# A change to a kernel

A Trainium2 kernel in raw Bass. Each change is traced through the code before it is run; then its result is given, and at the end why.

## The inputs

From the reference program:

~~~python
D_MODEL = 2048
BATCH = 1
SEQ = 256
DEPTH = 1
N_MIXERS = 2
GM_WIDTH = D_MODEL
GM_GROUPS = 8
GM_GROUP_DIM = GM_WIDTH // GM_GROUPS
GM_CHUNK = 128
NSA_HEAD_DIM = 128
NSA_HEADS = D_MODEL // NSA_HEAD_DIM
NSA_KV_HEADS = 4
NSA_GQA = NSA_HEADS // NSA_KV_HEADS
CMP_LEN = 32
CMP_STRIDE = 16
SEL_BLK = 64
SEL_TOPN = 16
SEL_LOCAL = 2
WINDOW = 512
Q_BLK = 128
FORCE = 1.0e4
NSA_Q_DIM = NSA_HEADS * NSA_HEAD_DIM
NSA_KV_DIM = NSA_KV_HEADS * NSA_HEAD_DIM
NSA_IN_DIM = NSA_Q_DIM + 6 * NSA_KV_DIM + 3 * NSA_HEADS
N_GROUPS = 4
EXP_PER_GROUP = 8
N_EXPERTS = N_GROUPS * EXP_PER_GROUP
TOP_K = 2
D_EXPERT = 512
MOE_BLK = 256
EPS = 1e-6
NEG = -1e30
kernel_name = "hybrid_gmlp_nsa_hmoe"
_drawn_inputs = setup_inputs
def setup_inputs(seed: int = 0) -> dict:
    key = jax.random.key(seed)
    keys = list(jax.random.split(key, 32))
    def nrm(shape, scale):
        return jax.random.normal(keys.pop(), shape, jnp.float32) * scale
    n_a = (DEPTH + N_MIXERS - 1) // N_MIXERS
    n_b = DEPTH // N_MIXERS
    Dh = NSA_HEAD_DIM
    return {
        "x": nrm((BATCH, SEQ, D_MODEL), 1.0),
        "norm_mix": 1.0 + nrm((DEPTH, D_MODEL), 0.02),
        "norm_ffn": 1.0 + nrm((DEPTH, D_MODEL), 0.02),
        "norm_final": 1.0 + nrm((D_MODEL,), 0.02),
        "a_w_in": nrm((n_a, D_MODEL, 2 * GM_WIDTH), D_MODEL ** -0.5),
        "a_ln_g": 1.0 + nrm((n_a, GM_WIDTH), 0.02),
        "a_ln_b": nrm((n_a, GM_WIDTH), 0.02),
        "a_w_s": nrm((n_a, GM_GROUPS, GM_CHUNK, GM_CHUNK), GM_CHUNK ** -0.5),
        "a_b_s": 1.0 + nrm((n_a, GM_GROUPS, GM_CHUNK), 0.02),
        "a_w_out": nrm((n_a, GM_WIDTH, D_MODEL), GM_WIDTH ** -0.5),
        "b_w_in": nrm((n_b, D_MODEL, NSA_IN_DIM), D_MODEL ** -0.5),
        "b_ck_pe": nrm((n_b, CMP_LEN, Dh), 0.1),
        "b_ck_w1": nrm((n_b, CMP_LEN * Dh, Dh), (CMP_LEN * Dh) ** -0.5),
        "b_ck_w2": nrm((n_b, Dh, Dh), Dh ** -0.5),
        "b_cv_pe": nrm((n_b, CMP_LEN, Dh), 0.1),
        "b_cv_w1": nrm((n_b, CMP_LEN * Dh, Dh), (CMP_LEN * Dh) ** -0.5),
        "b_cv_w2": nrm((n_b, Dh, Dh), Dh ** -0.5),
        "b_w_out": nrm((n_b, NSA_Q_DIM, D_MODEL), NSA_Q_DIM ** -0.5),
        "r_w_group": nrm((DEPTH, D_MODEL, N_GROUPS), D_MODEL ** -0.5),
        "r_b_group": nrm((DEPTH, N_GROUPS), 0.01),
        "r_w_exp": nrm((DEPTH, D_MODEL, N_EXPERTS), D_MODEL ** -0.5),
        "r_b_exp": nrm((DEPTH, N_EXPERTS), 0.01),
        "e_w_gate": nrm((DEPTH, N_EXPERTS, D_MODEL, D_EXPERT), D_MODEL ** -0.5),
        "e_w_up": nrm((DEPTH, N_EXPERTS, D_MODEL, D_EXPERT), D_MODEL ** -0.5),
        "e_w_down": nrm((DEPTH, N_EXPERTS, D_EXPERT, D_MODEL), D_EXPERT ** -0.5),
    }
def setup_inputs(seed=0):
    import zlib
    import numpy as np
    out = dict(_drawn_inputs(seed))
    spreads = {}
    factors = {'norm_final': 7.455,
     'a_ln_g': 20.812,
     'a_ln_b': 18.211,
     'a_b_s': 10.853,
     'r_b_group': 20.909,
     'r_b_exp': 16.46,
     'norm_ffn': 6.285}
    for name, (base, spread) in spreads.items():
        noise = np.random.default_rng([zlib.crc32(name.encode()), seed]).standard_normal(out[name].shape)
        drawn = base * np.exp(spread * noise) if base else spread * noise
        out[name] = jnp.asarray(drawn.astype(out[name].dtype))
    for name, factor in factors.items():
        out[name] = (out[name] * factor).astype(out[name].dtype)
    return out
~~~

## The kernel

This version passes the check below. Parts that the changes do not touch are left out, as marked.

~~~python
from contextlib import ExitStack
import concourse.bass as bass
from concourse import mybir
F32 = mybir.dt.float32
F32R = mybir.dt.float32r
I32 = mybir.dt.int32
BF16 = mybir.dt.bfloat16
ALU = mybir.AluOpType
ACT = mybir.ActivationFunctionType
AX_X = mybir.AxisListType.X
P = 128
EPS = 1e-6
CAP = 32
BIG = 1.0e30
def hybrid_layer(nc, x, norm_mix, norm_ffn, norm_final, w_in, ln_g, ln_b, w_s, b_s, w_out,
                 r_w_group, r_b_group, r_w_exp, r_b_exp, e_gate, e_up, e_down, out):
    _, T, D = x.shape
    NT = T // P
    KD = D // P
    NBLK = 512
    NB = D // NBLK
    GRP = w_s.shape[1]
    GD = D // GRP
    NGRP = r_w_group.shape[2]
    NEXP = r_w_exp.shape[2]
    EPG = NEXP // NGRP
    NR = NGRP + NEXP
    FE = e_gate.shape[3]
    FT = FE // P
    NC = 12
    KC = 4
    NDBL = 6
    HC = 8
    NQ = P // CAP
    MAXP = T // CAP
    assert (NT, KD, NB, FT, NQ, GD, NGRP * EPG) == (2, 16, 4, 4, 4, 256, NEXP)
    with ExitStack() as ctx:
        def sem(name):
            return ctx.enter_context(nc.semaphore(name))
        def sb(name, shape, dt=F32, stack=ctx):
            return stack.enter_context(nc.sbuf_tensor(name, shape, dt))
        ring = sb("ring", [P, NC, 2048])
        h = sb("h", [P, NT, D])
        v = sb("v", [P, NT, D])
        ident = sb("ident", [P, P])
        iota_cap = sb("iota_cap", [P, CAP])
        before = sb("before", [P, P], BF16)
        ones_bf = sb("ones_bf", [P, P], BF16)
        ones = sb("ones", [P, P])
        w_router = sb("w_router", [P, KD, NR])
        b_router = sb("b_router", [P, NR])
        col_rows = sb("col_rows", [2 * KD + GRP, P])
        cols_T = sb("cols_T", [P, 2 * KD + GRP])
        g_mix, g_ffn, bias_s = cols_T[:, 0:KD], cols_T[:, KD:2 * KD], cols_T[:, 2 * KD:2 * KD + GRP]
        v_stats = sb("v_stats", [P, NT, NB, 6])
        v_mean_var = sb("v_mean_var", [P, NT, 2])
        rows = sb("rows", [P, 12, NT])
        sumsq_h = sb("sumsq_h", [P, NT, NB])
        sumsq_o = sb("sumsq_o", [P, NT, NB])
        eps_col = sb("eps_col", [P, 1])
        iota_e = sb("iota_e", [P, NT, NEXP])
        mask = sb("mask", [P, NT, NEXP], BF16)
        rank_of = sb("rank_of", [P, NT, NEXP])
# ... lines 64 to 68 left out
        rstd_x, rms_x, ssq_x, rstd_v, std_v = (rows[:, i, :] for i in range(5))
        rstd_h, rms_h, ssq_h, rstd_o, rms_o, ssq_o = (rows[:, i, :] for i in range(5, 11))
        with ExitStack() as mixer:
            xT_hi = sb("xT_hi", [P, KD, T], F32R, mixer)
            xT_lo = sb("xT_lo", [P, KD, T], F32R, mixer)
            w_raw = sb("w_raw", [P, 4, 2, NBLK], F32, mixer)
            w_hi = sb("w_hi", [P, 2, 2, NBLK], F32R, mixer)
            w_lo = sb("w_lo", [P, 2, 2, NBLK], F32R, mixer)
            u = sb("u", [P, 2, NT, NBLK], F32, mixer)
            h_T = u[:, 0, :, :].rearrange("p a (b t) -> p (a b) t", t=T)
            square = u[:, 1, :, :]
        acc = sb("acc", [P, NT, D])
        late = sb("late", [P, 4, 2048])
        y = sb("y", [P, D])
        xeT = sb("xeT", [P, KC, NQ, CAP])
        gu = sb("gu", [P, 256])
        silu_g = sb("silu_g", [P, 2, 2 * CAP])
        hT = sb("hT", [P, 2, 2 * CAP])
        scatT = sb("scatT", [P, NT, P])
        scatT_x = sb("scatT_x", [CAP, NT, P])
        scat = sb("scat", [P, NT, P])
        scat_x = sb("scat_x", [P, NT, CAP])
        sel = sb("sel", [P, NT, CAP])
        iota_pass = sb("iota_pass", [P, CAP])
        with ExitStack() as router:
            lg = sb("lg", [P, NT, NR], F32, router)
            rt = sb("rt", [P, 12, NT, NEXP], F32, router)
            rc = sb("rc", [P, 8, NT], F32, router)
            rx = sb("rx", [P, 4, NEXP], F32, router)
        y_x = sb("y_x", [CAP, D])
        xe = w_router[:, :, :].rearrange("p k n -> p (k n)")[:, 0:NBLK]
        g_final = ring[:, 0, :]
        ws_raw = ring[:, 9, 0:GRP * P].rearrange("p (g s) -> p g s", g=GRP)
        ws_T = ring[:, 9, GRP * P:2 * GRP * P].rearrange("p (g s) -> p g s", g=GRP)
        g_ln, b_ln = ring[:, 10, :], ring[:, 11, :]
        bank = [ctx.enter_context(nc.psum_tensor(f"bank{i}", [P, NBLK], F32)) for i in range(8)]
        Z = [[bank[0], bank[1]], [bank[2], bank[3]]]
        X = bank[4:8]
        L = bank[6:8]
        R = bank[4]
        COUNTS = slice(128, 128 + NEXP)
        O = bank[0:4]
        XE, GU, TR, Y = bank[4], bank[5], bank[6], bank[7]
        x_in = [sem(f"x_in{q}") for q in range(NB)]
        raw_in = [sem(f"raw_in{s}") for s in range(4)]
        chunk_in = [sem(f"chunk_in{c}") for c in range(NC)]
        chunk_in_odd = [sem(f"chunk_in_odd{c}") for c in range(NDBL)]
        cols_in, cols_ps, cols_done = sem("cols_in"), sem("cols_ps"), sem("cols_done")
        ws_in, router_in, ln_in, final_in = sem("ws_in"), sem("router_in"), sem("ln_in"), sem("final_in")
        consts, ws_masked = sem("consts"), sem("ws_masked")
        xt_ps, xt_hi, xt_lo = sem("xt_ps"), sem("xt_hi"), sem("xt_lo")
        hi_done, lo_done, w_used = sem("hi_done"), sem("lo_done"), sem("w_used")
        v_ready, u_ready, y_done = sem("v_ready"), sem("u_ready"), sem("y_done")
        ln_step, ln_done, var_done, std_done = sem("ln_step"), sem("ln_done"), sem("var_done"), sem("std_done")
        wst_ps, wst_done = sem("wst_ps"), sem("wst_done")
        sv_ps, sv_done = sem("sv_ps"), sem("sv_done")
        yt_ps, yt_hi, yt_lo = sem("yt_ps"), sem("yt_hi"), sem("yt_lo")
        sumsq_x_done, rms_x_done, rstd_x_done = sem("sumsq_x_done"), sem("rms_x_done"), sem("rstd_x_done")
        h_done, sumsq_h_done = sem("h_done"), sem("sumsq_h_done")
        ht_ps, ht_act, ht_dve = sem("ht_ps"), sem("ht_act"), sem("ht_dve")
        router_w_ready, count_f_ready = sem("router_w_ready"), sem("count_f_ready")
        ssq_h_done, rms_h_done = sem("ssq_h_done"), sem("rms_h_done")
        logits_ps, mask_done, ranks_ps, exp_in, exp_done = (
            sem("logits_ps"), sem("mask_done"), sem("ranks_ps"), sem("exp_in"), sem("exp_done"))
        r_step, counts_ready, extra_ready, p_step = (
            sem("r_step"), sem("counts_ready"), sem("extra_ready"), sem("p_step"))
        acc_init, iota_moved = sem("acc_init"), sem("iota_moved")
        extras_over = sem("extras_over")
        chunk_used, no_more_passes = sem("chunk_used"), sem("no_more_passes")
        out_ready_act, acc_g_done = sem("out_ready_act"), sem("acc_g_done")
        ssq_o_done, ssq_o_sum, rms_o_done, rstd_o_done, out_ready, out_stored = (
            sem("ssq_o_done"), sem("ssq_o_sum"), sem("rms_o_done"), sem("rstd_o_done"), sem("out_ready"), sem("out_stored"))
        class PassSems:
            def __init__(self, s):
                self.sel = sem(f"sel_ready{s}")
                self.xe_ps = sem(f"xe_ps{s}")
                self.xe = sem(f"xe_ready{s}")
                self.xeT_ps = sem(f"xeT_ps{s}")
                self.xeT = sem(f"xeT_ready{s}")
                self.gu_ps = sem(f"gu_ps{s}")
                self.gu = sem(f"gu_ready{s}")
                self.tr_ps = sem(f"tr_ps{s}")
                self.silu = sem(f"silu_ready{s}")
                self.hT = sem(f"hT_ready{s}")
                self.y_ps = sem(f"y_ps{s}")
                self.y = sem(f"y_ready{s}")
                self.scat_ps = sem(f"scat_ps{s}")
                self.scatT = sem(f"scatT_ready{s}")
                self.scattered = sem(f"scattered{s}")
                self.o_free = sem(f"o_free{s}")
        first, extra = PassSems(""), PassSems("_x")
        def adds_done(n_scatters):
            return n_scatters * NT * NB + NB
        def w_in_half(col, hc):
            return w_in[0, hc * 2 * P:(hc + 1) * 2 * P, bass.ds(col, NBLK)].rearrange("(j p) n -> p j n", p=P)
        def w_out_half(col, hc):
            return w_out[0, hc * 2 * P:(hc + 1) * 2 * P, col:col + NBLK].rearrange("(j p) n -> p j n", p=P)
        def expert_chunk(e, c):
            if c < 8:
                w, k = (e_gate, e_up)[c % 2], c // 2
                return w[0, e, k * KC * P:(k + 1) * KC * P, :].rearrange("(j p) n -> p j n", p=P)
            return e_down[0, e, (c - 8) * P:(c - 7) * P, :]
        def slot_of(c, odd):
            if odd and c < NDBL:
                return v[:, c, :] if c < NT else late[:, c - NT, :]
            return ring[:, c, :]
        def load_chunk(sp, e, c, odd):
            dst = slot_of(c, odd)
            if c < 8:
                dst = dst.rearrange("p (j n) -> p j n", j=KC)
            sp.dma_start(dst, expert_chunk(e, c)).then_inc((chunk_in_odd if odd and c < NDBL else chunk_in)[c], 16)
        def wait_chunk(pe, c, g, q):
            if c >= NDBL:
                pe.wait_ge(chunk_in[c], 16 * (NQ * g + q + 1))
            else:
                pe.wait_ge((chunk_in, chunk_in_odd)[q % 2][c], 16 * (NQ // 2 * g + q // 2 + 1))
        def experts(eng, run_pass, scatter, after_extra, at_start=None, before_extra=None):
            with eng.Fori(0, NEXP // NQ) as g:
                for q in range(NQ):
                    e = NQ * g + q
                    count = eng.value_load(count_i[0:1, bass.ds(e, 1)], min_val=0, max_val=T)
                    if at_start is not None:
                        with eng.If(count <= CAP):
                            at_start()
                        with eng.Else():
                            eng.nop()
                    run_pass(first, e, q, e, g)
                    with eng.If(count > CAP):
                        eng.wait_ge(extra_ready, 1)
                        eng.wait_ge(first.y, e + 1)
                        eng.wait_ge(first.o_free, NT * NB * g + NB)
                        n_extra = eng.value_load(extra_i[0:1, bass.ds(e, 1)], min_val=1, max_val=MAXP - 1)
                        n_before = eng.value_load(extra_before_i[0:1, bass.ds(e, 1)], min_val=0,
                                                  max_val=T * 2 // CAP)
                        if before_extra is not None:
                            before_extra()
                        with eng.Fori(0, n_extra) as i:
                            run_pass(extra, n_before + i, q, e, g)
                            scatter(extra, n_before + i)
                        eng.wait_ge(extra.o_free, adds_done(n_before + n_extra))
                        after_extra()
                    with eng.Else():
                        eng.nop()
                scatter(first, g)
        block = ctx.enter_context(nc.Block())
        @block.sync
        def _(sp):
            def load_half(src, n, hc, fresh=False):
                if not fresh:
                    sp.wait_ge(lo_done, HC * n + hc - 3)
                sp.dma_start(w_raw[:, hc % 4, :, :], src).then_inc(raw_in[hc % 4], 16)
            for q in range(NB):
                cols = slice(q * NBLK, (q + 1) * NBLK)
                sp.dma_start(h[:, :, cols], x[0, :, cols].rearrange("(t p) d -> p t d", p=P)).then_inc(x_in[q], 16)
                load_half(w_in_half(D, q), 0, q, fresh=True)
            for n in range(2 * NB):
                col = D + n * NBLK if n < NB else (n - NB) * NBLK
                for hc in range(4 if n == 0 else 0, HC):
                    load_half(w_in_half(col, hc), n, hc)
                load_chunk(sp, 0, n, False)
            for n in range(NB):
                for hc in range(HC):
                    load_half(w_out_half(n * NBLK, hc), 2 * NB + n, hc)
                c = 2 * NB + n
                if c == 9:
                    sp.wait_ge(sv_ps, NT * GRP // 2)
                if c == 10:
                    sp.wait_ge(ln_done, NT * NB)
                load_chunk(sp, 0, c, False)
                if n in (1, 2):
                    if n == 1:
                        sp.wait_ge(yt_ps, KD // 2)
                    load_chunk(sp, 1, n - 1, True)
            def load_expert(e, odd):
                is_1 = isinstance(e, int)
                for c in range(NT if is_1 else 0, NC):
                    if c == 0:
                        sp.wait_ge(no_more_passes, e - 1)
                    if c == NDBL:
                        sp.wait_ge(no_more_passes, e)
                    if c < NDBL:
                        if not is_1:
                            sp.wait_ge(chunk_used, (NC - 3) * (e - 2) + c // 2 * 2 + 2)
                    elif c < 8:
                        sp.wait_ge(first.gu_ps, e)
                    elif c == NC - 1:
                        sp.wait_ge(first.y_ps, e)
                    else:
                        sp.wait_ge(chunk_used, (NC - 3) * (e - 1) + c - 1)
                    load_chunk(sp, e, c, odd)
            sp.wait_ge(w_used, 3 * NB * HC)
            load_expert(1, True)
            with sp.Fori(1, NEXP // 2) as m:
                load_expert(2 * m, False)
                load_expert(2 * m + 1, True)
            sp.dma_start(g_final, norm_final.rearrange("(a d) -> a d", a=1).partition_broadcast(P)
                         ).then_inc(final_in, 16)
            for t in range(NT):
                for j in range(2):
                    sp.wait_ge((out_ready, out_ready_act)[j], t + 1)
                    cols = slice(j * D // 2, (j + 1) * D // 2)
                    sp.dma_start(out[0, t * P:(t + 1) * P, cols], acc[:, t, cols]).then_inc(out_stored, 16)
            sp.wait_ge(out_stored, 16 * NT * 2)
        @block.gpsimd
        def _(pool):
            pool.memset(ones[:, :], 1.0).then_inc(p_step, 1)
            pool.memset(eps_col[:, :], EPS).then_inc(consts, 1)
            pool.wait_ge(p_step, 1)
            pool.affine_select(out=ident[:, :], in_=ones[:, :], compare_op=ALU.is_equal, fill=0.0, base=0,
                               pattern=[[-1, P]], channel_multiplier=1).then_inc(consts, 1)
            pool.dma_start(ws_raw, w_s[0].rearrange("g t s -> t g s")).then_inc(ws_in, 16)
            pool.dma_start(w_router[:, :, 0:NGRP], r_w_group[0].rearrange("(k p) n -> p k n", p=P)).then_inc(router_in, 16)
            pool.dma_start(w_router[:, :, NGRP:NR], r_w_exp[0].rearrange("(k p) n -> p k n", p=P)).then_inc(router_in, 16)
            pool.dma_start(b_router[:, 0:NGRP], r_b_group.partition_broadcast(P)).then_inc(router_in, 16)
            pool.dma_start(b_router[:, NGRP:NR], r_b_exp.partition_broadcast(P)).then_inc(router_in, 16)
            pool.dma_start(g_ln, ln_g.partition_broadcast(P)).then_inc(ln_in, 16)
            pool.dma_start(b_ln, ln_b.partition_broadcast(P)).then_inc(ln_in, 16)
            pool.affine_select(out=before[:, :], in_=ones[:, :], compare_op=ALU.is_gt, fill=0.0, base=0,
                               pattern=[[1, P]], channel_multiplier=-1).then_inc(consts, 1)
            pool.memset(ones_bf[:, :], 1.0).then_inc(consts, 1)
            pool.iota(iota_cap[:, :], pattern=[[1, CAP]], base=0, channel_multiplier=0,
                      allow_small_or_imprecise_dtypes=True).then_inc(consts, 1)
            pool.iota(iota_e[:, :, :], pattern=[[0, NT], [1, NEXP]], base=0, channel_multiplier=0,
                      allow_small_or_imprecise_dtypes=True).then_inc(consts, 1)
            pool.wait_ge(router_in, 16 * 4)
            pool.wait_ge(cols_done, 1)
# ... lines 295 to 301 left out
            for t in range(NT):
                pool.tensor_copy(acc[:, t, :], h[:, t, :]).then_inc(acc_init, 1)
            steps = [1]
            def then_step(ins):
                ins.then_inc(p_step, 1)
                steps[0] += 1
                pool.wait_ge(p_step, steps[0])
# ... lines 309 to 324 left out
        IDENT_READY, ALL_CONSTS = 2, 6
        @block.scalar
        def _(act):
# ... lines 328 to 332 left out
            act.wait_ge(cols_done, 1)
            def hi_half(n, hc, fresh=False):
                if not fresh:
                    act.wait_ge(w_used, HC * n + hc - 1)
                act.wait_ge(raw_in[hc % 4], 16 * (2 * n + hc // 4 + 1))
                act.copy(w_hi[:, hc % 2, :, :], w_raw[:, hc % 4, :, :]).then_inc(hi_done, 1)
            def gelu_block(n, parity, dst, done):
                act.wait_ge(w_used, HC * (n + 1))
                for t in range(NT):
                    act.activation(dst(t), Z[parity][t][:, :], ACT.Gelu_apprx_tanh,
                                   scale=rstd_x[:, t:t + 1]).then_inc(done, 1)
            def square_x(t):
                act.activation(v[:, t, :], h[:, t, :], ACT.Square, accum_out=ssq_x[:, t:t + 1]).then_inc(sumsq_x_done, 1)
            for hc in range(HC):
                for k in (2 * hc, 2 * hc + 1):
# ... lines 348 to 359 left out
            with act.Fori(0, NB // 2) as m:
                for i in range(2):
                    n = 2 * m + 1 + i
                    hi_half(n, 0)
                    hi_half(n, 1)
                    gelu_block(n - 1, i, lambda t: v[:, t, bass.ds((2 * m + i) * NBLK, NBLK)], v_ready)
                    for hc in range(2, HC):
                        hi_half(n, hc)
# ... lines 368 to 384 left out
            def bias_v(i):
                g, t = i // NT * 2, i % NT
                act.wait_ge(sv_ps, i + 1)
                for j in range(2):
                    r = act.activation(v[:, t, (g + j) * GD:(g + j + 1) * GD], X[i % 4][:, j * GD:(j + 1) * GD],
                                       ACT.Identity, bias=bias_s[:, g + j:g + j + 1])
                r.then_inc(sv_done, 1)
# ... lines 392 to 401 left out
            def yT_hi(i):
                act.wait_ge(w_used, HC * (2 * NB - 1) + i + 1)
                act.wait_ge(yt_ps, i + 1)
                act.copy(xT_hi[:, 2 * i:2 * i + 2, :], X[i % 4][:, :].rearrange("p (k t) -> p k t", k=2)
                         ).then_inc(yt_hi, 1)
# ... lines 407 to 420 left out
            def sumsq_block(b):
                for t in range(NT):
                    act.wait_ge(h_done, NT * b + t + 1)
                    act.activation(square[:, t, :], h[:, t, b * NBLK:(b + 1) * NBLK], ACT.Square,
                                   accum_out=sumsq_h[:, t, b:b + 1]).then_inc(sumsq_h_done, 1)
            def hT_first(b):
                act.wait_ge(ht_ps, 2 * b + 1)
                act.copy(h_T[:, 0:2, :], X[0][:, :].rearrange("p (k t) -> p k t", k=2)).then_inc(ht_act, 1)
# ... lines 429 to 440 left out
            act.activation(rows[:, 11, 0:1], eps_col[:, :], ACT.Exp)
            for i in range(2):
                act.wait_ge(exp_in, i + 1)
                src = (rt[:, 1, :, 0:NGRP], rc[:, 4, :])[i]
                act.activation((rt[:, 2, :, 0:NGRP], rc[:, 5, :])[i], src, ACT.Exp).then_inc(exp_done, 1)
            def run_pass(s, n, q, e, g):
                act.activation(rows[:, 11, 0:1], eps_col[:, :], ACT.Silu)
                act.wait_ge(s.xe_ps, n + 1)
                act.copy(xe, XE[:, :]).then_inc(s.xe, 1)
                act.wait_ge(s.gu_ps, n + 1)
                act.copy(gu[:, :], GU[:, 0:256]).then_inc(s.gu, 1)
                act.wait_ge(s.tr_ps, n + 1)
                act.activation(silu_g[:, :, :], TR[:, 0:256].rearrange("p (b c) -> p b c", b=2)[:, :, 0:2 * CAP],
                               ACT.Silu).then_inc(s.silu, 1)
                act.wait_ge(s.y_ps, n + 1)
                dst = y[q * CAP:(q + 1) * CAP, :] if s is first else y_x[:, :]
                for j in range(NB):
                    ins = act.copy(dst[:, j * NBLK:(j + 1) * NBLK], Y[j * CAP:(j + 1) * CAP, :])
                ins.then_inc(s.y, 1)
            def scatter(s, m):
                act.wait_ge(s.scat_ps, m + 1)
                if s is first:
                    act.copy(scatT[:, :, :], XE[:, 0:NT * P].rearrange("p (a t) -> p a t", a=NT)).then_inc(s.scatT, 1)
                else:
                    act.copy(scatT_x[:, :, :], XE[0:CAP, 0:NT * P].rearrange("p (a t) -> p a t", a=NT)
                             ).then_inc(s.scatT, 1)
            act.wait_ge(counts_ready, 1)
            experts(act, run_pass, scatter, after_extra=lambda: act.sem_inc(extras_over, 1))
            for t in range(NT):
                for j in range(NB):
                    act.wait_ge(first.o_free, adds_done(NEXP // NQ - 1) + NB * t + j + 1)
                    act.activation(ring[:, 1 + t, j * NBLK:(j + 1) * NBLK], acc[:, t, j * NBLK:(j + 1) * NBLK], ACT.Square,
                                   accum_out=sumsq_o[:, t, j:j + 1]).then_inc(ssq_o_done, 1)
                if t == 0:
                    act.activation(rows[:, 11, 0:1], eps_col[:, :], ACT.Sqrt)
            for t in range(NT):
                act.wait_ge(ssq_o_sum, t + 1)
                act.activation(rms_o[:, t:t + 1], ssq_o[:, t:t + 1], ACT.Sqrt, scale=1.0 / D,
                               bias=eps_col[:, :]).then_inc(rms_o_done, 1)
                act.wait_ge(rstd_o_done, t + 1)
                act.activation(acc[:, t, D // 2:D], h[:, t, D // 2:D], ACT.Copy, scale=rstd_o[:, t:t + 1]
                               ).then_inc(out_ready_act, 1)
        @block.vector
        def _(dve):
            dve.sem_inc(first.o_free, NB)
            dve.sem_inc(extra.o_free, NB)
            dve.wait_ge(cols_done, 1)
            def lo_half(n, hc):
                dve.wait_ge(hi_done, HC * n + hc + 1)
                dve.tensor_tensor(w_lo[:, hc % 2, :, :], w_raw[:, hc % 4, :, :],
                                  w_hi[:, hc % 2, :, :].bitcast(F32), ALU.subtract).then_inc(lo_done, 1)
            for hc in range(HC):
                for k in (2 * hc, 2 * hc + 1):
                    dve.wait_ge(xt_hi, k + 1)
                    dve.scalar_tensor_tensor(out=xT_lo[:, k, :], in0=X[k % 4][:, 0:T], scalar=g_mix[:, k:k + 1],
                                             in1=xT_hi[:, k, :].bitcast(F32), op0=ALU.mult, op1=ALU.subtract
                                             ).then_inc(xt_lo, 1)
                lo_half(0, hc)
            dve.wait_ge(rms_x_done, 1)
            dve.reciprocal(rstd_x, rms_x).then_inc(rstd_x_done, 1)
            with dve.Fori(1, NB + 1) as n:
                for hc in range(3):
                    lo_half(n, hc)
                for t in range(NT):
                    dve.wait_ge(v_ready, NT * n - NT + t + 1)
                    dve.bn_stats(v_stats[:, t, bass.ds(n - 1, 1), :], v[:, t, bass.ds((n - 1) * NBLK, NBLK)]
                                 ).then_inc(ln_step, 1)
                for hc in range(3, HC):
# ... lines 509 to 520 left out
            def norm_v(t, b):
                cols = slice(b * NBLK, (b + 1) * NBLK)
                dve.scalar_tensor_tensor(out=v[:, t, cols], in0=v[:, t, cols], scalar=v_mean_var[:, t, 0:1],
                                         in1=g_ln[:, cols], op0=ALU.subtract, op1=ALU.mult).then_inc(ln_step, 1)
                dve.wait_ge(ln_step, NT * NB + 2 + NB * t + b)
                dve.scalar_tensor_tensor(out=v[:, t, cols], in0=v[:, t, cols], scalar=rstd_v[:, t:t + 1],
                                         in1=b_ln[:, cols], op0=ALU.mult, op1=ALU.add).then_inc(ln_done, 1)
# ... lines 528 to 532 left out
            def gate_v(b):
                for t in range(NT):
                    dve.wait_ge(u_ready, NT * b + t + 1)
                    dve.wait_ge(sv_done, NT * (b + 1))
                    cols = slice(b * NBLK, (b + 1) * NBLK)
                    dve.tensor_tensor(v[:, t, cols], u[:, b % 2, t, :], v[:, t, cols], ALU.mult).then_inc(y_done, 1)
            n = NB + 2
# ... lines 540 to 543 left out
            def yT_lo(i):
                dve.wait_ge(yt_hi, i + 1)
                dve.tensor_tensor(xT_lo[:, 2 * i:2 * i + 2, :], X[i % 4][:, :].rearrange("p (k t) -> p k t", k=2),
                                  xT_hi[:, 2 * i:2 * i + 2, :].bitcast(F32), ALU.subtract).then_inc(yt_lo, 1)
# ... lines 548 to 561 left out
            def hT_second(b):
                dve.wait_ge(ht_ps, 2 * b + 2)
                dve.tensor_copy(h_T[:, 2:4, :], X[1][:, :].rearrange("p (k t) -> p k t", k=2)
                                ).then_inc(ht_dve, 1)
            def add_x(b):
                dve.wait_ge(w_used, HC * (2 * NB + b + 1))
                for t in range(NT):
                    cols = slice(b * NBLK, (b + 1) * NBLK)
                    dve.tensor_tensor(h[:, t, cols], Z[b % 2][t][:, :], h[:, t, cols], ALU.add).then_inc(h_done, 1)
            for b in range(NB - 1):
# ... lines 572 to 584 left out
            def then_step(ins):
                ins.then_inc(r_step, 1)
                steps[0] += 1
                dve.wait_ge(r_step, steps[0])
            def bc(ap, n):
                return ap.unsqueeze(2).to_broadcast([P, NT, n])
            def first_of(onehot, values, best, n, scratch):
                then_step(dve.tensor_tensor(scratch, values, bc(best, n), ALU.is_equal))
                then_step(dve.scalar_tensor_tensor(out=scratch, in0=scratch, scalar=-1000.0, in1=iota_e[:, :, 0:n],
                                                   op0=ALU.mult, op1=ALU.add))
                then_step(dve.tensor_reduce(rc[:, 7, :], scratch, AX_X, ALU.min))
                then_step(dve.tensor_tensor(onehot, scratch, bc(rc[:, 7, :], n), ALU.is_equal))
# ... lines 597 to 645 left out
            def run_pass(s, n, q, e, g):
# ... lines 647 to 652 left out
                for t in range(NT):
                    rank = rank_of[:, t, bass.ds(e, 1)]
                    dve.tensor_scalar(sel[:, t, :], iota[:, :], rank, rstd_h[:, t:t + 1], ALU.is_equal, ALU.mult)
                    dst = scat[:, t, q * CAP:(q + 1) * CAP] if s is first else scat_x[:, t, :]
                    ins = dve.tensor_scalar(dst, iota[:, :], rank, weight_of[:, t, bass.ds(e, 1)],
                                            ALU.is_equal, ALU.mult)
                ins.then_inc(s.sel, 1)
# ... lines 660 to 667 left out
            def scatter(s, m):
                for t in range(NT):
                    for j in range(NB):
                        dve.wait_ge(s.scattered, NT * NB * m + NB * t + j + 1)
                        cols = slice(j * NBLK, (j + 1) * NBLK)
                        dve.tensor_tensor(acc[:, t, cols], O[j][:, :], acc[:, t, cols], ALU.add).then_inc(s.o_free, 1)
            dve.wait_ge(acc_init, NT)
            def first_ranks():
                dve.tensor_copy(iota_pass[:, :], iota_cap[:, :])
                dve.drain()
            experts(dve, run_pass, scatter, after_extra=lambda: dve.sem_inc(extras_over, 1),
                    before_extra=first_ranks)
            dve.wait_ge(final_in, 16)
            dve.wait_ge(first.xe_ps, NEXP)
            for t in range(NT):
                for j in range(NB):
                    cols = slice(j * NBLK, (j + 1) * NBLK)
                    dve.wait_ge(first.o_free, adds_done(NEXP // NQ - 1) + NB * t + j + 1)
                    dve.tensor_tensor(h[:, t, cols], acc[:, t, cols], g_final[:, cols], ALU.mult).then_inc(acc_g_done, 1)
            for t in range(NT):
                dve.wait_ge(ssq_o_done, NB * (t + 1))
# ... lines 689 to 692 left out
                dve.wait_ge(rstd_o_done, t + 1)
                dve.tensor_scalar(acc[:, t, 0:D // 2], h[:, t, 0:D // 2], rstd_o[:, t:t + 1], None, ALU.mult
                                  ).then_inc(out_ready, 1)
        @block.tensor
        def _(pe):
# ... lines 698 to 701 left out
            def transpose_x(k):
                pe.wait_ge(x_in[k * P // NBLK], 16)
                if k >= 4:
                    pe.wait_ge(xt_lo, k - 3)
                for t in range(NT):
                    ins = pe.transpose(X[k % 4][:, t * P:(t + 1) * P], h[:, t, k * P:(k + 1) * P], ident[:, :])
                ins.then_inc(xt_ps, 1)
            def column_block(n, parity, ready=None, midway=None):
                for hc in range(HC):
                    pe.wait_ge(lo_done, HC * n + hc + 1)
                    for j in range(2):
                        k = 2 * hc + j
                        if ready is not None:
                            ready(k)
                        for t in range(NT):
                            toks = slice(t * P, (t + 1) * P)
                            for part, (a, b) in enumerate(((xT_hi, w_hi), (xT_hi, w_lo), (xT_lo, w_hi))):
                                ins = pe.matmul(Z[parity][t][:, :], a[:, k, toks], b[:, hc % 2, j, :],
                                                start=(k == 0 and part == 0), stop=(k == KD - 1 and part == 2))
                    ins.then_inc(w_used, 1)
                    if midway is not None:
                        midway(hc)
            for k in range(4):
                transpose_x(k)
            pe.wait_ge(cols_done, 1)
            def next_x(hc):
                for k in (2 * hc + 4, 2 * hc + 5):
                    if k < KD:
                        transpose_x(k)
# ... lines 731 to 742 left out
            def mix_v(i):
                g, t = i // NT * 2, i % NT
                if i == 0:
                    pe.wait_ge(wst_done, GRP // 2)
                    pe.wait_ge(ln_done, NT * NB)
                if i >= 4:
                    pe.wait_ge(sv_done, i - 3)
                for j in range(2):
                    ins = pe.matmul(X[i % 4][:, j * GD:(j + 1) * GD], ws_T[:, g + j, :],
                                    v[:, t, (g + j) * GD:(g + j + 1) * GD], start=True, stop=True)
                ins.then_inc(sv_ps, 1)
            pe.wait_ge(u_ready, NT)
            column_block(NB + 2, 0, midway=mix_v)
            def transpose_y(i):
                pe.wait_ge(y_done, NT * (i // 2 + 1))
                if i < 4:
                    pe.wait_ge(sv_done, NT * GRP // 2)
                else:
                    pe.wait_ge(yt_lo, i - 3)
                for j in range(2):
                    for t in range(NT):
                        ins = pe.transpose(X[i % 4][:, j * T + t * P:j * T + (t + 1) * P],
                                           v[:, t, (2 * i + j) * P:(2 * i + j + 1) * P], ident[:, :])
                ins.then_inc(yt_ps, 1)
            pe.wait_ge(u_ready, 2 * NT)
            column_block(NB + 3, 1, midway=lambda hc: transpose_y(hc) if hc < HC - 2 else None)
            def transpose_h(b):
                pe.wait_ge(h_done, NT * (b + 1))
# ... lines 771 to 781 left out
            def logits(b):
                if b == 0:
                    pe.wait_ge(router_w_ready, 1)
                pe.wait_ge(ht_act, b + 1)
                pe.wait_ge(ht_dve, b + 1)
                for t in range(NT):
                    for k in range(4 * b, 4 * b + 4):
                        ins = pe.matmul(L[t][:, 0:NR], h_T[:, k - 4 * b, t * P:(t + 1) * P], w_router[:, k, :],
                                        start=(k == 0), stop=(k == KD - 1))
                    if b == NB - 1:
                        ins.then_inc(logits_ps, 1)
            for b in range(NB):
                def midway(hc):
                    if b == 0 and hc in (1, 2):
                        transpose_y(HC - 2 + hc - 1)
                    if b and hc == 3:
                        transpose_h(b - 1)
                    if b and hc == 6:
                        logits(b - 1)
                if b < 2:
                    pe.wait_ge(u_ready, NT * (b + 3))
                else:
                    pe.wait_ge(h_done, NT * (b - 1))
                column_block(2 * NB + b, b % 2, (lambda k: pe.wait_ge(yt_lo, k // 2 + 1)) if b == 0 else None, midway)
            transpose_h(NB - 1)
            logits(NB - 1)
            pe.wait_ge(consts, ALL_CONSTS)
            pe.wait_ge(mask_done, 1)
            pe.matmul(R[:, 0:NEXP], before[:, :], mask[:, 0, :], start=True, stop=True)
            pe.matmul(R[:, NEXP:2 * NEXP], ones_bf[:, :], mask[:, 0, :], start=True, stop=False)
            pe.matmul(R[:, NEXP:2 * NEXP], before[:, :], mask[:, 1, :], start=False, stop=True)
            pe.matmul(R[:, COUNTS], ones_bf[:, :], mask[:, 0, :], start=True, stop=False)
            pe.matmul(R[:, COUNTS], ones_bf[:, :], mask[:, 1, :], start=False, stop=True).then_inc(ranks_ps, 1)
            def run_pass(s, n, q, e, g):
                is_first = s is first
                pe.wait_ge(s.sel, n + 1)
                for t in range(NT):
                    for j in range(NB):
                        ins = pe.matmul(XE[j * CAP:(j + 1) * CAP, :], sel[:, t, :],
                                        h[:, t, j * NBLK:(j + 1) * NBLK], start=(t == 0), stop=(t == NT - 1))
                ins.then_inc(s.xe_ps, 1)
                pe.wait_ge(s.xe, n + 1)
                for b in range(KC):
                    ins = pe.transpose(TR[:, b * P:(b + 1) * P], xe[:, b * P:(b + 1) * P], ident[:, :])
                ins.then_inc(s.xeT_ps, 1)
                pe.wait_ge(s.xeT, n + 1)
                for kc in range(FT):
                    if is_first:
                        wait_chunk(pe, 2 * kc, g, q)
                        wait_chunk(pe, 2 * kc + 1, g, q)
                    for kk in range(KC):
                        for c in range(NQ):
                            half = kk * FE + (c % 2) * 256
                            ins = pe.matmul(GU[c * CAP:(c + 1) * CAP, 0:256], xeT[:, kk, kc, :],
                                            slot_of(2 * kc + c // 2, q % 2)[:, half:half + 256],
                                            start=(kc == 0 and kk == 0), stop=(kc == FT - 1 and kk == KC - 1))
                    if is_first and kc < FT - 1:
                        ins.then_inc(chunk_used, 2)
                ins.then_inc(s.gu_ps, 1)
                if is_first and q == NQ - 1:
                    transpose_scat(first)
                pe.wait_ge(s.gu, n + 1)
                for b in range(2):
                    ins = pe.transpose(TR[:, b * P:(b + 1) * P], gu[:, b * P:(b + 1) * P], ident[:, :])
                ins.then_inc(s.tr_ps, 1)
                pe.wait_ge(s.hT, n + 1)
                for f in range(FT):
                    if is_first:
                        wait_chunk(pe, 8 + f, g, q)
                    for j in range(NB):
                        ins = pe.matmul(Y[j * CAP:(j + 1) * CAP, :], hT[:, f % 2, (f // 2) * CAP:(f // 2 + 1) * CAP],
                                        ring[:, 8 + f, j * NBLK:(j + 1) * NBLK], start=(f == 0), stop=(f == FT - 1))
                    if is_first and f < FT - 1:
                        ins.then_inc(chunk_used, 1)
                ins.then_inc(s.y_ps, 1)
                if not is_first:
                    transpose_scat(extra)
            def transpose_scat(s):
                for t in range(NT):
                    if s is first:
                        ins = pe.transpose(XE[:, t * P:(t + 1) * P], scat[:, t, :], ident[:, :])
                    else:
                        ins = pe.transpose(XE[0:CAP, t * P:(t + 1) * P], scat_x[:, t, :], ident[:, :])
                ins.then_inc(s.scat_ps, 1)
            def scatter(s, m):
                a, b = (scatT, y) if s is first else (scatT_x, y_x)
                pe.wait_ge(s.scatT, m + 1)
                pe.wait_ge(s.y, NQ * (m + 1) if s is first else m + 1)
                for t in range(NT):
                    for j in range(NB):
                        pe.wait_ge(s.o_free, NT * NB * m + NB * t + j + 1)
                        pe.matmul(O[j][:, :], a[:, t, :], b[:, j * NBLK:(j + 1) * NBLK],
                                  start=True, stop=True).then_inc(s.scattered, 1)
            pe.wait_ge(counts_ready, 1)
            experts(pe, run_pass, scatter, at_start=lambda: pe.sem_inc(no_more_passes, 1),
                    after_extra=lambda: pe.sem_inc(no_more_passes, 1))
_INS = ["x", "norm_mix", "norm_ffn", "norm_final", "a_w_in", "a_ln_g", "a_ln_b", "a_w_s", "a_b_s", "a_w_out",
        "r_w_group", "r_b_group", "r_w_exp", "r_b_exp", "e_w_gate", "e_w_up", "e_w_down"]
def kernel(**inputs):
    import numpy as _np
    import concourse.bacc as _bacc
    from concourse.bass_utils import run_bass_kernel_spmd as _run
    nc = _bacc.Bacc("TRN2", target_bir_lowering=False, num_devices=1)
    arrays, args = {}, []
    for name in _INS:
        a = _np.ascontiguousarray(inputs[name])
        arrays[f"in_{name}"] = a
        args.append(nc.dram_tensor(f"in_{name}", a.shape, mybir.dt.from_np(a.dtype), kind="ExternalInput").ap())
    out = nc.dram_tensor("out_h", inputs["x"].shape, F32, kind="ExternalOutput").ap()
    hybrid_layer(nc, *args, out)
    r = _run(nc, [arrays], core_ids=[0])
    return r.results[0]["out_h"]
~~~

## The check

Each version is built for the chip and then run in the instruction-level simulator with its race detector on. The run must end, and the outputs must be finite and agree with the reference within bounds. A version can fail by a data race, a semaphore race, a deadlock, NaN or inf, wrong values, a read of memory that it has not written, or a refusal by the build. The simulator fills memory that was never written with NaN and refuses most reads of bytes that still belong to an earlier tile.

## Change 1, to the kernel above

~~~diff
--- before.py
+++ after.py
@@ -29,7 +29,7 @@
     FT = FE // P
     NC = 12
     KC = 4
-    NDBL = 6
+    NSGL = 6
     HC = 8
     NQ = P // CAP
     MAXP = T // CAP
@@ -97,7 +97,7 @@
             rx = sb("rx", [P, 4, NEXP], F32, router)
         y_x = sb("y_x", [CAP, D])
         xe = w_router[:, :, :].rearrange("p k n -> p (k n)")[:, 0:NBLK]
-        g_final = ring[:, 0, :]
+        g_final = ring[:, NSGL, :]
         ws_raw = ring[:, 9, 0:GRP * P].rearrange("p (g s) -> p g s", g=GRP)
         ws_T = ring[:, 9, GRP * P:2 * GRP * P].rearrange("p (g s) -> p g s", g=GRP)
         g_ln, b_ln = ring[:, 10, :], ring[:, 11, :]
@@ -112,7 +112,7 @@
         x_in = [sem(f"x_in{q}") for q in range(NB)]
         raw_in = [sem(f"raw_in{s}") for s in range(4)]
         chunk_in = [sem(f"chunk_in{c}") for c in range(NC)]
-        chunk_in_odd = [sem(f"chunk_in_odd{c}") for c in range(NDBL)]
+        chunk_in_odd = {c: sem(f"chunk_in_odd{c}") for c in range(NSGL, NC)}
         cols_in, cols_ps, cols_done = sem("cols_in"), sem("cols_ps"), sem("cols_done")
         ws_in, router_in, ln_in, final_in = sem("ws_in"), sem("router_in"), sem("ln_in"), sem("final_in")
         consts, ws_masked = sem("consts"), sem("ws_masked")
@@ -169,16 +169,16 @@
                 return w[0, e, k * KC * P:(k + 1) * KC * P, :].rearrange("(j p) n -> p j n", p=P)
             return e_down[0, e, (c - 8) * P:(c - 7) * P, :]
         def slot_of(c, odd):
-            if odd and c < NDBL:
-                return v[:, c, :] if c < NT else late[:, c - NT, :]
+            if odd and c >= NSGL:
+                return v[:, c - NSGL, :] if c < NSGL + NT else late[:, c - NSGL - NT, :]
             return ring[:, c, :]
         def load_chunk(sp, e, c, odd):
             dst = slot_of(c, odd)
             if c < 8:
                 dst = dst.rearrange("p (j n) -> p j n", j=KC)
-            sp.dma_start(dst, expert_chunk(e, c)).then_inc((chunk_in_odd if odd and c < NDBL else chunk_in)[c], 16)
+            sp.dma_start(dst, expert_chunk(e, c)).then_inc((chunk_in_odd if odd and c >= NSGL else chunk_in)[c], 16)
         def wait_chunk(pe, c, g, q):
-            if c >= NDBL:
+            if c < NSGL:
                 pe.wait_ge(chunk_in[c], 16 * (NQ * g + q + 1))
             else:
                 pe.wait_ge((chunk_in, chunk_in_odd)[q % 2][c], 16 * (NQ // 2 * g + q // 2 + 1))
@@ -238,29 +238,20 @@
                 if n in (1, 2):
                     if n == 1:
                         sp.wait_ge(yt_ps, KD // 2)
-                    load_chunk(sp, 1, n - 1, True)
-            def load_expert(e, odd):
-                is_1 = isinstance(e, int)
-                for c in range(NT if is_1 else 0, NC):
+                    load_chunk(sp, 1, NSGL + n - 1, True)
+            def load_expert(e, odd, chunks):
+                for c in chunks:
                     if c == 0:
-                        sp.wait_ge(no_more_passes, e - 1)
-                    if c == NDBL:
                         sp.wait_ge(no_more_passes, e)
-                    if c < NDBL:
-                        if not is_1:
-                            sp.wait_ge(chunk_used, (NC - 3) * (e - 2) + c // 2 * 2 + 2)
-                    elif c < 8:
-                        sp.wait_ge(first.gu_ps, e)
-                    elif c == NC - 1:
-                        sp.wait_ge(first.y_ps, e)
-                    else:
-                        sp.wait_ge(chunk_used, (NC - 3) * (e - 1) + c - 1)
+                    if c < NSGL:
+                        sp.wait_ge(chunk_used, (NSGL // 2) * (e - 1) + c // 2 + 1)
                     load_chunk(sp, e, c, odd)
             sp.wait_ge(w_used, 3 * NB * HC)
-            load_expert(1, True)
+            load_expert(1, True, range(NSGL + NT, NC))
+            load_expert(1, True, range(NSGL))
             with sp.Fori(1, NEXP // 2) as m:
-                load_expert(2 * m, False)
-                load_expert(2 * m + 1, True)
+                load_expert(2 * m, False, range(NC))
+                load_expert(2 * m + 1, True, range(NC))
             sp.dma_start(g_final, norm_final.rearrange("(a d) -> a d", a=1).partition_broadcast(P)
                          ).then_inc(final_in, 16)
             for t in range(NT):
@@ -469,7 +460,7 @@
             for t in range(NT):
                 for j in range(NB):
                     act.wait_ge(first.o_free, adds_done(NEXP // NQ - 1) + NB * t + j + 1)
-                    act.activation(ring[:, 1 + t, j * NBLK:(j + 1) * NBLK], acc[:, t, j * NBLK:(j + 1) * NBLK], ACT.Square,
+                    act.activation(ring[:, NSGL + 1 + t, j * NBLK:(j + 1) * NBLK], acc[:, t, j * NBLK:(j + 1) * NBLK], ACT.Square,
                                    accum_out=sumsq_o[:, t, j:j + 1]).then_inc(ssq_o_done, 1)
                 if t == 0:
                     act.activation(rows[:, 11, 0:1], eps_col[:, :], ACT.Sqrt)
@@ -835,8 +826,8 @@
                             ins = pe.matmul(GU[c * CAP:(c + 1) * CAP, 0:256], xeT[:, kk, kc, :],
                                             slot_of(2 * kc + c // 2, q % 2)[:, half:half + 256],
                                             start=(kc == 0 and kk == 0), stop=(kc == FT - 1 and kk == KC - 1))
-                    if is_first and kc < FT - 1:
-                        ins.then_inc(chunk_used, 2)
+                    if is_first and kc < NSGL // 2:
+                        ins.then_inc(chunk_used, 1)
                 ins.then_inc(s.gu_ps, 1)
                 if is_first and q == NQ - 1:
                     transpose_scat(first)
@@ -851,8 +842,6 @@
                     for j in range(NB):
                         ins = pe.matmul(Y[j * CAP:(j + 1) * CAP, :], hT[:, f % 2, (f // 2) * CAP:(f // 2 + 1) * CAP],
                                         ring[:, 8 + f, j * NBLK:(j + 1) * NBLK], start=(f == 0), stop=(f == FT - 1))
-                    if is_first and f < FT - 1:
-                        ins.then_inc(chunk_used, 1)
                 ins.then_inc(s.y_ps, 1)
                 if not is_first:
                     transpose_scat(extra)
~~~

### Trace

**Step 1. The diff, hunk by hunk.**
- `NDBL = 6` becomes `NSGL = 6`: chunks 0..5 are now to have one slot and chunks 6..11 two.
- `g_final` moves from ring slot 0 to ring slot 6.
- `chunk_in_odd` becomes a dict keyed 6..11.
- `slot_of`, `load_chunk` and `wait_chunk`: the odd copy now belongs to c >= 6, with 6,7 in `v[:, 0..1, :]` and 8..11 in `late[:, 0..3, :]`.
- The early loads of expert 1 become chunks 6 and 7. `load_expert` takes a list of chunks, and the waits on `first.gu_ps`, `first.y_ps` and the old `chunk_used` levels go.
- ACT's final Square scratch moves from ring slots 1,2 to 7,8.
- PE gate/up: `chunk_used` +1 for kc 0..2. PE down: the `chunk_used` increment is removed; the matmul line itself is context.

**Step 2. Names, keys and shapes.** `chunk_in_odd[c]` is indexed only under `odd and c >= NSGL` or in `wait_chunk`'s else branch, so keys 6..11 suffice. `c - NSGL - NT` for c = 8..11 gives 0..3, inside `late`'s four rows. Chunks 6,7 are reshaped to (j n) with j = 4, 2048 elements, as before. No printed line still uses `NDBL`; the left-out lines cannot be checked. The six odd semaphores remain six, and no buffer grows.

**Step 3. Early odd loads.** Expert 1's chunks 6,7 go to `v[:, 0]` and `v[:, 1]`, after `sp.wait_ge(yt_ps, KD // 2)`, that is 8 increments, the last transposes that read v. The four `late` loads follow `sp.wait_ge(w_used, 3 * NB * HC)`, at the point where `late` was first filled before. The slots and the wait are the old ones with new contents, so no new overlap with the mixer's memory appears here.

**Step 4. Does the `chunk_used` level match its increments?** PE increments once at kc 0, 1, 2 of each first pass: 3 per expert. Expert e, chunk c waits `3*(e-1) + c//2 + 1`.
- e = 1: c = 0,1 wait 1; c = 2,3 wait 2; c = 4,5 wait 3. These are expert 0's kc 0, 1, 2.
- e = 16, c = 4: 3*15 + 3 = 48, expert 15's kc 2.
- e = 31, c = 5: 93, expert 30's kc 2.

Extra passes do not increment, and `no_more_passes >= e` at c = 0 means that expert e-1 has either no extra or has finished its extras, so single slots are not overwritten under an extra pass.

**Step 5. Deadlock?** Load e, c = 0 needs expert e-1's kc 0, which needs chunks 0,1 of e-1, queued earlier on SP. Expert 1: SP queues 8..11, then 0..5, with 6,7 already issued. `no_more_passes >= 1` comes from expert 0, whose twelve chunks were issued in the mixer. Every wait points back, so no cycle.

**Step 6. Can a wait be met by the wrong load?** Single chunks: `chunk_in[c]` for expert e waits 16*(e+1), and load e+1 is issued only after PE used load e. Double chunks: even experts wait 16*(2g + q//2 + 1); g = 0, q = 2 gives 32, the second even load. Load 2 of chunk 8 follows expert 1's kc 2, by which time PE has passed expert 0's wait for 16. The odd counter behaves likewise. Counts agree.

**Step 7. Who reads the odd copies?** Gate/up uses `slot_of(2 * kc + c // 2, q % 2)`, so for kc = 3, odd q, it reads v. The down projection, unchanged, reads `ring[:, 8 + f, j * NBLK:(j + 1) * NBLK]` whatever q is. Its guard is `wait_chunk(pe, 8 + f, g, q)`, which for q = 1 waits `chunk_in_odd[8 + f]`, the load into `late[:, f, :]`. No printed line reads `late`.

Trip q = 1, g = 0: expert 1's weights for f = 0 sit in `late[:, 0]`; the matmul reads ring slot 8, which still holds expert 0's `e_down` rows, or expert 2's if that load has landed. Every odd expert is multiplied by another expert's down weights. Those values are finite and wrong, since ring slots 8..11 were written for expert 0.

**Step 8. Is that read ordered with the next write of ring 8..11?** SP, e = 2: chunk 5 waits `chunk_used >= 3*1 + 3 = 6`, expert 1's kc 2. Chunks 6..11 then go out with no further wait, chunk 8 into ring slot 8. PE's expert 1 is then at kc 3, with transposes and the Y matmuls still ahead. These read ring 8..11, having waited only on `chunk_in_odd`. Nothing signals SP when they end: `first.y_ps` is no longer waited on by SP, and the down `chunk_used` increment is gone. Nothing makes PE wait for expert 2's load before those reads either; `chunk_in[8] >= 32` is waited on only by expert 2. Write and read of the same bytes are unordered, in each of the odd experts up to 29. Had the reads used `late`, the even load would touch only slots last read by expert 0, before expert 1's kc 2 in PE order; the Trainium skill's TensorE page states that matmuls start and complete in program order.

**Step 9. `g_final` in ring slot 6.** After `load_expert(31, True, range(NC))` SP issues `g_final` with no wait. The last wait met was 93, expert 30's kc 2. Expert 30 is q = 2, even, so its kc = 3 gate/up matmuls read `slot_of(6, 0)`, ring slot 6, after that point. DMA write and matmul read are again unordered: a second race, independent of step 7. The old code ended with `first.y_ps >= 31` before this DMA, and that wait left with the hunk.

**Step 10. ACT scratch in ring slots 7 and 8.** The Squares wait `first.o_free` at `adds_done(7) + ...`, reached by DVE after the last scatter's matmuls, which PE runs after all first passes. Those writes are ordered behind every matmul read, and the last ring 7,8 loads (expert 30) were waited on by PE. This one is safe.

**Step 11. Weighing.** Two faults stem from the down matmul keeping `ring[:, 8 + f, ...]`: an unordered overlap of expert 2's load with expert 1's read, and wrong weights for odd experts. A third is `g_final` over expert 30's chunk 6. The overlap has no ordering edge on any schedule, and it arises during the run, whereas wrong numbers appear only at the comparison at the end. The forecast is that the race detector reports ring slots 8..11 first; should it miss this, wrong values would follow.

Verdict before the run: it fails with a data race (chance of passing: 2 in 100).

### Result

The version failed with a data race.

~~~text
RaceCondition: Single-core race (core 0)
READ(ring) without proper synchronization with prior op WRITE(ring) that updates chunk_in8 to 32, but this READ only waited on chunk_in8 >= 16. The prior op is SDMA packets on HWDGE queue of SP (qSPDynamicHW) engines 0,1,2,3,4,5,6,7,8,9,10,11,12,13,14,15 (#132 on engine 0).
Prior Instruction I-327 :  SP DMACopy out=[dt.float32@ring_set+16384:[[24576, 128], [1, 2048]], R64[SP_bcreg0_lo:SP_bcreg0_hi]] in=[dt.float32@in_e_w_down_set:R[SP_tmp_296][[2048, 128], [1, 2048]], R64[SP_bcreg0_lo:SP_bcreg0_hi]] queue=qSPDynamicHW mode=Copy oob_is_err=True cce_op=AluOpType.bypass single_packet=False ant_dge_precooked=True  update:S[chunk_in8]+=16
Current Instruction I-4238 :  PE Matmult wait:S[chunk_in_odd8]>=R[PE_tmp_3887] out=[dt.float32@bank7_set:[[512, 32], [1, 512]]] in=[dt.float32@ring_set+16384:[[24576, 128], [1, 512]], dt.float32@hT_set:[[128, 128], [1, 32]]] start_tensor_calc=True stop_tensor_calc=False tile_size=(128, 32) tile_position=(0, 0) 
~~~

## Trying a fix

Steps 7 and 8 found this: I-4238 waits on `chunk_in_odd8` yet reads `ring_set+16384`, slot 8, while I-327 takes `chunk_in8` to 32 there. The down matmul must read through `slot_of`. Step 9's unguarded `g_final` needs expert 30's gate/up finished: `first.gu_ps` at `NEXP - 1`.

~~~diff
--- before.py
+++ after.py
@@ -253,4 +253,5 @@
                 load_expert(2 * m, False, range(NC))
                 load_expert(2 * m + 1, True, range(NC))
+            sp.wait_ge(first.gu_ps, NEXP - 1)
             sp.dma_start(g_final, norm_final.rearrange("(a d) -> a d", a=1).partition_broadcast(P)
                          ).then_inc(final_in, 16)
@@ -842,5 +843,6 @@
                     for j in range(NB):
                         ins = pe.matmul(Y[j * CAP:(j + 1) * CAP, :], hT[:, f % 2, (f // 2) * CAP:(f // 2 + 1) * CAP],
-                                        ring[:, 8 + f, j * NBLK:(j + 1) * NBLK], start=(f == 0), stop=(f == FT - 1))
+                                        slot_of(8 + f, q % 2)[:, j * NBLK:(j + 1) * NBLK],
+                                        start=(f == 0), stop=(f == FT - 1))
                 ins.then_inc(s.y_ps, 1)
                 if not is_first:
~~~

Odd experts now read `late`, which the awaited load filled; each later load of either copy follows the next expert's kc 2 and the end of extra passes. For `g_final`, 31 `first.gu_ps` increments cover the gate/up matmuls of expert 30's first pass, and `no_more_passes >= 31` covers its extras. Neither wait depends on `g_final`, so no cycle appears, and no buffer or semaphore is added. The remaining risk is a left-out line that uses `NDBL` or the moved slots; a pass is likely. Chance of passing: 90 in 100.

The patched version passed the check.

The run confirms, in the simulator only and not on a chip, that the two edits together pass. The `slot_of` edit cures both the race and the wrong weights. The `g_final` wait closes a race that no run reported, and neither edit was tested alone. The wait gives up only the overlap of the `g_final` load with expert 30's remaining gate/up matmuls. The printed code shows no further place to mend.

## Why change 1 failed

The rule comes from the message: a read must be synchronised with the write of its bytes. In the original kernel odd chunks 8..11 lived in `ring`, and SP waited on down-matmul `chunk_used` levels and `first.y_ps`. The same rule holds for `g_final`: its write must follow the slot's last read.

A chip would be harmed, by the code alone: even without overlap, odd experts multiply by another expert's down weights (not run).

The trace in hindsight. The forecast was right, and steps 7 and 8 decided it. Step 8's "Nothing signals SP when they end" and "in each of the odd experts up to 29" are too broad: for count > CAP, `no_more_passes` rises only after the extras, and `load_expert` waits for it, so such an expert's reads are ordered before the next load. Step 11's "no ordering edge on any schedule" is too broad in the same way. Step 9's race likewise needs expert 30 to have no extra pass; no run reported it, and the patched version adds a wait for it. Step 10's "reached by DVE after the last scatter's matmuls" is false for every Square but the last: the first waits for `adds_done(7)` + 1 = 61, which comes after the first of eight adds, and only the last waits for all eight. Its conclusion holds through PE order. Step 2 left unprinted lines open.

To carry over. When a change moves which buffer slots are doubled, check that every consumer takes its operand through the same slot function as its wait, and that each later write into a slot whose waits were dropped is still ordered after that slot's last read.
